# A change to a kernel

A Trainium2 kernel in Tile. Each change is traced through the code before it is run; then its result is given, and at the end why.

## The inputs

From the reference program:

~~~python
D_MODEL = 1024
BATCH = 1
SEQ = 1024
DEPTH = 1
CHUNK = 64
N_META = 16
D_MIX = D_MODEL
D_LRU = D_MIX // 2
D_ATT = D_MIX - D_LRU
N_ATT_HEADS = 4
ATT_VDIM = D_ATT // N_ATT_HEADS
ATT_QKDIM = ATT_VDIM // 2
D_QK = N_ATT_HEADS * 2 * ATT_QKDIM
ROT_DIM = ATT_QKDIM // 4
ROPE_THETA = 500000.0
N_LRU_BLOCKS = 8
LRU_BLOCK = D_LRU // N_LRU_BLOCKS
CONV_W = 4
LRU_C = 8.0
Q_BLOCK = 128
EPS = 1e-6
SUBLN_EPS = 1e-5
D_IN = 2 * D_QK + D_ATT + D_ATT + D_LRU + D_LRU
kernel_name = "hybrid_diffattn_rglru_meta_chunk_causal"
_first_inputs = setup_inputs
_narrow_inputs = setup_inputs
~~~

The reference program's inputs, by name, type and shape:

~~~text
x: float32 [1, 1024, 1024]
meta_tokens: float32 [16, 1024]
norm_w: float32 [1, 1024]
w_in: float32 [1, 1024, 3072]
conv_w: float32 [1, 4, 512]
conv_b: float32 [1, 512]
w_rgate: float32 [1, 8, 64, 64]
b_rgate: float32 [1, 512]
w_igate: float32 [1, 8, 64, 64]
b_igate: float32 [1, 512]
lru_L: float32 [1, 512]
lambda_q1: float32 [1, 64]
lambda_k1: float32 [1, 64]
lambda_q2: float32 [1, 64]
lambda_k2: float32 [1, 64]
subln_w: float32 [1, 128]
w_out: float32 [1, 1024, 1024]
final_norm_w: float32 [1024]
~~~

## The kernel

This version passes the check below. Parts that the changes do not touch are left out, as marked.

~~~python
from contextlib import ExitStack
import numpy as np
import concourse.bass as bass
import concourse.tile as tile
from concourse import mybir
from concourse._compat import with_exitstack
F32 = mybir.dt.float32
F32R = mybir.dt.float32r
F16 = mybir.dt.float16
BF16 = mybir.dt.bfloat16
AF = mybir.ActivationFunctionType
OP = mybir.AluOpType
AX = mybir.AxisListType
P = 128
NM = 16
S = 1024
T = NM + S
D = 1024
KC = D // P
NT = S // P
NH = 4
NMAP = 8
NB = 4
LAM_INIT = 0.2
EPS = 1e-6
SUBLN_EPS = 1e-5
LOG2E = 1.4426950408889634
NEG = -3.0e38
G_XL, G_GL, G_Q, G_K, G_GA, G_V = range(6)
@with_exitstack
def hybrid_layer_kernel(ctx: ExitStack, tc: tile.TileContext, xT, x, metaT, meta, w6, nwT,
                        par, wg, lamv, subw, w_out, fnw, cosT, sinT, ident, sel, bmask, out):
    nc = tc.nc
    V, A, G, PE = nc.vector, nc.scalar, nc.gpsimd, nc.tensor
    dma = nc.sync.dma_start
    const = ctx.enter_context(tc.tile_pool(name="const", bufs=1))
    big = ctx.enter_context(tc.tile_pool(name="big", bufs=1))
    dram = ctx.enter_context(tc.tile_pool(name="dram", bufs=1, space=bass.MemoryType.DRAM))
    psS = ctx.enter_context(tc.tile_pool(name="psS", bufs=2, space=bass.MemoryType.PSUM))
    psM = ctx.enter_context(tc.tile_pool(name="psM", bufs=3, space=bass.MemoryType.PSUM))
    psO = ctx.enter_context(tc.tile_pool(name="psO", bufs=1, space=bass.MemoryType.PSUM))
    ctx.enter_context(tc.manual_schedule())
    BUFS = {"X": 16, "W": 10, "raw": 6, "work": 12, "K": 4, "V": 4}
    def slot(tag, shape, dt=F32, name=None):
        return big.tile(shape, dt, tag=tag, bufs=BUFS[tag], name=name or tag)
    def cst(shape, dt=F32, name=None):
        return const.tile(shape, dt, name=name)
    def bank(shape, dt=F32, name="psm"):
        return psM.tile(shape, dt, tag="M", name=name)
    def two_banks():
        return psS.tile([P, S], F32, tag="S", name="pss")
    bg = []
    credit = [0.0]
    chains = []
    def chain(g):
        chains.append(g)
    def tick(us):
        for g in list(chains):
            if next(g, "end") == "end":
                chains.remove(g)
        credit[0] = min(credit[0] + us, 4.0)
        while bg and bg[0][0] <= credit[0]:
            c, f = bg.pop(0)
            credit[0] -= c
            if f is None:
                break
            f()
    def later(*items):
        bg.extend(items)
    def soon(*items):
        bg[0:0] = items
    CH = 1.3
    nw = cst([P, KC], name="nw")
    dma(nw, nwT)
    xs, wt = {}, {}
    f2 = {g: cst([P, KC], name=f"f2_{g}") for g in (G_Q, G_K, G_V)}
    ss = cst([P, NT + 1], name="ss")
    V.memset(ss, 1.0)
    def xk(hl, h, k):
        return xs[hl, h, k // 2][:, k % 2, :]
    def load_x(k, h):
        c = slice(h * 512, (h + 1) * 512)
        if k % 2 == 0:
            for hl in range(2):
                xs[hl, h, k // 2] = slot("X", [P, 2, 512], F32R, name="xs")
        r = slot("work", [P, 512], name="xraw")
        dma(r, xT[k * P:(k + 1) * P, c])
        hi, lo = xk(0, h, k), xk(1, h, k)
        A.activation(hi, r, AF.Copy, scale=nw[:, k:k + 1])
        V.scalar_tensor_tensor(lo, r, nw[:, k:k + 1], hi.bitcast(F32), op0=OP.mult, op1=OP.subtract)
    raws = {}
    def fetch_w(g, k):
        r = raws[g, k] = slot("raw", [P, 512], name="wraw")
        dma(r, w6[g, k * P:(k + 1) * P, :])
    def split_w(g, k):
        r = raws.pop((g, k))
        w = slot("W", [P, 2, 512], F32R, name="w")
        A.activation(w[:, 0, :], r, AF.Copy)
        if g in f2:
            A.activation(w[:, 1, :], r, AF.Square, scale=nw[:, k:k + 1], accum_out=f2[g][:, k:k + 1])
        V.tensor_tensor(w[:, 1, :], r, w[:, 0, :].bitcast(F32), op=OP.subtract)
        wt[g, k] = w
    def load_xt(t):
        n = P if t < NT else NM
        r = slot("work", [n, D], name="xt")
        dma(r, x[t * P:(t + 1) * P, :] if t < NT else meta)
        A.activation(r, r, AF.Square, accum_out=ss[:n, t:t + 1])
    def fm_step(ps, g, b, k, h):
        w = wt[g, k]
        c = slice(b * P, (b + 1) * P)
        PE.matmul(ps, w[:, 0, c], xk(0, h, k), start=(k == 0), stop=False)
        PE.matmul(ps, w[:, 0, c], xk(1, h, k), start=False, stop=False)
        PE.matmul(ps, w[:, 1, c], xk(0, h, k), start=False, stop=(k == KC - 1))
    def fm_block(g, b):
        ps = two_banks()
        for k in range(KC):
            for h in range(2):
                fm_step(ps[:, h * 512:(h + 1) * 512], g, b, k, h)
            yield ps
    def tm_step(ps, g, t, k):
        h, c = t // 4, slice(t % 4 * P, (t % 4 + 1) * P)
        w = wt[g, k]
        PE.matmul(ps, xk(0, h, k)[:, c], w[:, 0, :], start=(k == 0), stop=False)
        PE.matmul(ps, xk(1, h, k)[:, c], w[:, 0, :], start=False, stop=False)
        PE.matmul(ps, xk(0, h, k)[:, c], w[:, 1, :], start=False, stop=(k == KC - 1))
    def meta_mm(ps, g, k):
        PE.matmul(ps, xm[:, k, :], wt[g, k][:, 0, :], start=(k == 0), stop=False)
        PE.matmul(ps, xm[:, k, :], wt[g, k][:, 1, :], start=False, stop=(k == KC - 1))
    def meta_rows(ps):
        m = slot("raw", [2 * NM, 512], name="mrows")
        A.copy(m, ps)
        return m
    def meta_cols(m):
        ps = bank([P, 4, NM], name="psmc")
        for b in range(4):
            PE.matmul(ps[:, b, :], m[:, b * P:(b + 1) * P], sl[:, 0:NM], start=True, stop=True)
        mc = cst([P, 4, NM], name="mcol")
        V.tensor_copy(mc, ps)
        return mc
    def head_start(k):
        fetch_w(G_XL, k)
        split_w(G_XL, k)
        load_x(k, 0)
        load_x(k, 1)
    pxa, pxb = two_banks(), two_banks()
    px6, px7, px8 = (bank([P, 512], name="psx") for _ in range(3))
    px9 = psO.tile([P, 512], F32, tag="O", name="psx4")
# ... lines 148 to 203 left out
    rstd = cst([P, NT + 1], name="rstd")
    V.tensor_scalar(ss, ss, 1.0 / D, EPS, op0=OP.mult, op1=OP.add)
    G.tensor_tensor(rstd, ss, pw[:, :NT + 1], op=OP.pow)
    r_d = dram.tile([1, T], F32, name="r_d")
    rt = r_d.tensor
    dma(bass.AP(tensor=rt, offset=r_d.offset, ap=[[1, NM], [1, 1]]), rstd[:NM, NT:NT + 1])
    dma(bass.AP(tensor=rt, offset=r_d.offset + NM, ap=[[1, P], [P, NT]]), rstd[:, 0:NT])
    Rb = slot("V", [P, T], name="Rb")
    dma(Rb, bass.AP(tensor=rt, offset=r_d.offset, ap=[[0, P], [1, T]]))
    def last_two(b):
        for k in (KC - 2, KC - 1):
            for h in range(2):
                fm_step(halves[b][h], G_XL, b, k, h)
    XL = [slot("work", [P, T], name="XL") for _ in range(NB)]
    def xl_evac(b):
        if b < 2:
            V.tensor_tensor(XL[b][:, NM:], (pxa, pxb)[b], Rb[:, NM:], op=OP.mult)
        else:
            for h in range(2):
                s = slice(NM + h * 512, NM + (h + 1) * 512)
                V.tensor_tensor(XL[b][:, s], halves[b][h], Rb[:, s], op=OP.mult)
# ... lines 225 to 250 left out
    V.tensor_tensor(lnsw, lnsw, nlam, op=OP.max)
    V.tensor_scalar(lnsw, lnsw, float(T), 1.0, op0=OP.mult, op1=OP.add)
# ... lines 253 to 255 left out
    V.tensor_scalar(z, e, 2.0, None, op0=OP.add)
    V.reciprocal(z, z)
    V.tensor_tensor(z, z, e, op=OP.mult)
    z2 = cst([P, NB], name="spz2")
    V.tensor_tensor(z2, z, z, op=OP.mult)
# ... lines 261 to 263 left out
        V.tensor_tensor(sp4, sp4, z2, op=OP.mult)
        V.tensor_scalar(sp4, sp4, 1.0 / c, None, op0=OP.add)
    V.scalar_tensor_tensor(sp4, sp4, 2.0, z, op0=OP.mult, op1=OP.mult)
    V.scalar_tensor_tensor(sp4, nL, 0.0, sp4, op0=OP.max, op1=OP.add)
    V.tensor_scalar(sp4, sp4, 4.0, None, op0=OP.mult)
    wgr = slot("V", [P, NB, 2, P], name="wgr")
    dma(wgr, wg)
    cosR = slot("K", [P, T], name="cosR")
    dma(cosR, cosT)
    sinR = slot("K", [P, T], name="sinR")
# ... lines 274 to 280 left out
    def xl_meta():
        mc = meta_cols(mrx)
        for b in range(NB):
            V.tensor_tensor(XL[b][:, 0:NM], mc[:, b, :], Rb[:, 0:NM], op=OP.mult)
    sc = cst([P, 3], name="sc")
    isc = cst([P, 3], name="isc")
    def f16_scale(g):
        j = {G_Q: 0, G_K: 1, G_V: 2}[g]
        ps = bank([P, KC], name="psf")
        PE.matmul(ps, ones, f2[g], start=True, stop=True)
        f = cst([P, 1], name=f"f{g}")
        V.tensor_reduce(f, ps, axis=AX.X, op=OP.add)
        V.tensor_scalar(f, f, 2.0 ** -80, 2.0 ** -20, op0=OP.max, op1=OP.mult)
        G.tensor_tensor(sc[:, j:j + 1], f, pw[:, 0:1], op=OP.pow)
        V.reciprocal(isc[:, j:j + 1], sc[:, j:j + 1])
    lru_d = dram.tile([P, NB, 2, S], F32R, name="lru_d")
    L = [{} for _ in range(NB)]
    def lru_conv(b):
        xx = XL[b]
        def init():
            c = L[b]["c"] = slot("work", [P, T], name="xc")
            A.activation(c, xx, AF.Identity, scale=pr[:, b, 3:4], bias=pr[:, b, 4:5])
        def tap(j):
            c, o = L[b]["c"], 3 - j
            V.scalar_tensor_tensor(c[:, o:], xx[:, :T - o], pr[:, b, j:j + 1], c[:, o:],
                                   op0=OP.mult, op1=OP.add)
        later((0, init), (1.2, lambda: tap(2)), (1.2, lambda: tap(1)), (1.2, lambda: tap(0)))
    def lru_split(b):
        def hi():
            L[b]["ch"] = slot("K", [P, S], F32R, name="xch")
            L[b]["cl"] = slot("K", [P, S], F32R, name="xcl")
            A.copy(L[b]["ch"], L[b]["c"][:, NM:])
        def lo():
            V.tensor_tensor(L[b]["cl"], L[b]["c"][:, NM:], L[b]["ch"].bitcast(F32), op=OP.subtract)
        later((0, hi), (1.15, lo))
    def lru_gates(b):
        def gate(j, h):
            ch, cl = L[b]["ch"], L[b]["cl"]
            if h == 0:
                L[b]["ti"[j]] = slot("work", [P, T], name=f"gate{j}")
            r, bias = L[b]["ti"[j]], pr[:, b, 5 + j:6 + j]
            if h == 2:
                ps = bank([P, NM], name="psgm")
                PE.matmul(ps, wgr[:, b, j, :], L[b]["c"][:, 0:NM], start=True, stop=True)
                A.activation(r[:, 0:NM], ps, AF.Sigmoid, bias=bias)
                return
            ps = bank([P, 512], name="psg")
            s = slice(h * 512, (h + 1) * 512)
            PE.matmul(ps, wgh[:, b, j, :], ch[:, s], start=True, stop=False)
            PE.matmul(ps, wgh[:, b, j, :], cl[:, s], start=False, stop=False)
            PE.matmul(ps, wgl[:, b, j, :], ch[:, s], start=False, stop=True)
            A.activation(r[:, NM + h * 512:NM + (h + 1) * 512], ps, AF.Sigmoid, bias=bias)
        def tanh():
            t = L[b]["t"]
            A.activation(t, t, AF.Tanh, scale=sp4[:, b:b + 1])
            a = L[b]["a"] = slot("work", [P, T], name="a")
            A.activation(a, t, AF.Identity, bias=1.0)
        for j in range(2):
            for h in range(3):
                later((0, lambda j=j, h=h: gate(j, h)), (0, None))
        later((0, tanh))
    def lru_decay(b):
        def rec(q):
            s = slice(q * 208, (q + 1) * 208)
            V.reciprocal(L[b]["a"][:, s], L[b]["a"][:, s])
        def ic():
            V.tensor_tensor(L[b]["i"], L[b]["i"], L[b]["c"], op=OP.mult)
        later(*[(1.35, lambda q=q: rec(q)) for q in range(5)], (1.15, ic))
    def lru_scan(b):
        def root():
            A.activation(L[b]["t"], L[b]["t"], AF.Sqrt, scale=2.0 ** 116, bias=e16)
        def mult():
            t = L[b]["t"]
            V.scalar_tensor_tensor(t, t, 2.0 ** -57, L[b]["a"], op0=OP.mult, op1=OP.mult)
            A.activation(L[b]["a"], L[b]["a"], AF.Identity, scale=2.0, bias=mone)
        def drive():
            t, i = L[b]["t"], L[b]["i"]
            V.tensor_tensor(t[:, 1:], t[:, 1:], i[:, 1:], op=OP.mult)
            V.tensor_copy(t[:, 0:1], i[:, 0:1])
        def scan():
            V.tensor_tensor_scan(L[b]["i"], L[b]["a"], L[b]["t"], 0.0, op0=OP.mult, op1=OP.add)
        return [(0, root), (1.2, mult), (1.2, drive), (1.15, scan)]
    def gl_evac(b, ps):
        def scale():
            g = L[b]["g"] = slot("work", [P, S], name="gl")
            V.tensor_tensor(g, ps, Rb[:, NM:], op=OP.mult)
            sg = L[b]["s"] = slot("work", [P, S], name="gls")
            A.activation(sg, g, AF.Sigmoid)
        def silu():
            V.tensor_tensor(L[b]["g"], L[b]["g"], L[b]["s"], op=OP.mult)
        return [(1.13, scale)], [(1.13, silu)]
    def lru_out(b):
        def mul():
            g = L[b]["g"]
            V.tensor_tensor(g, g, L[b]["i"][:, NM:], op=OP.mult)
            yh = L[b]["yh"] = slot("work", [P, S], F32R, name="yh")
            A.copy(yh, g)
            nc.gpsimd.dma_start(lru_d[:, b, 0, :], yh)
        def lo():
            yl = slot("work", [P, S], F32R, name="yl")
            V.tensor_tensor(yl, L[b]["g"], L[b]["yh"].bitcast(F32), op=OP.subtract)
            nc.gpsimd.dma_start(lru_d[:, b, 1, :], yl)
        later((1.13, mul), (1.13, lo))
    qk_d = {G_Q: dram.tile([NMAP, P, S], F16, name="q_d"), G_K: dram.tile([NMAP, P, T], F16, name="k_d")}
    def qk_evac(g, b, ps):
        n0 = NM if g == G_Q else 0
        n = T - n0
        j = 0 if g == G_Q else 1
        d = qk_d[g]
        B = {}
        def rope0():
            B["f"], B["tmp"] = slot("work", [P, n], name="qk"), slot("work", [P, n], name="ropet")
            V.tensor_tensor(B["f"][:, NM - n0:], ps, cosR[:, NM:], op=OP.mult)
        def rope1(a):
            o, i = slice(a, a + 64), slice(64 - a, 128 - a)
            V.tensor_tensor(B["tmp"][o, NM - n0:], ps[i], sinR[i, NM:], op=OP.mult)
        def rope2():
            f, tmp = B["f"], B["tmp"]
            if g == G_K:
                m = kst["mc"]
                V.tensor_tensor(f[:, 0:NM], m[:, 0, :], cosR[:, 0:NM], op=OP.mult)
                for a in (0, 64):
                    o, i = slice(a, a + 64), slice(64 - a, 128 - a)
                    V.tensor_tensor(tmp[o, 0:NM], m[i, 0, :], sinR[i, 0:NM], op=OP.mult)
            V.tensor_tensor(f, f, tmp, op=OP.add)
        def scale():
            f = B["f"] = slot("work", [P, n], name="qk")
            V.tensor_tensor(f[:, NM - n0:], ps, Rb[:, NM:], op=OP.mult)
            if g == G_K:
                V.tensor_tensor(f[:, 0:NM], kst["mc"][:, b, :], Rb[:, 0:NM], op=OP.mult)
        def store(hl, o):
            if b == 0:
                for half in range(2):
                    nc.gpsimd.dma_start(d[:, hl * 64 + half * 8:hl * 64 + half * 8 + 8, :],
                                        o[half * 64:(half + 1) * 64, :])
            else:
                r0 = hl * 64 + 16 * b
                nc.gpsimd.dma_start(d[:, r0:r0 + 16, :], o)
        def hi():
            h = B["h"] = slot("work", [P, n], F16, name="f16h")
            A.activation(h, B["f"], AF.Copy, scale=sc[:, j:j + 1])
            store(0, h)
        def lo():
            o = slot("work", [P, n], F16, name="f16l")
            V.scalar_tensor_tensor(o, B["f"], sc[:, j:j + 1], B["h"], op0=OP.mult, op1=OP.subtract)
            store(1, o)
        if b == 0:
            first = [(1.15, rope0), (1.15, lambda: rope1(0)), (1.15, lambda: rope1(64))]
            if g == G_K:
                first += [(0, None), (0.2, k_meta)]
            first.append((1.15, rope2))
        else:
            first = [(1.15, scale)]
        return first + [(0, hi), (1.2, lo)]
    kst = {}
    def k_meta():
        ps = bank([P, 4, NM], name="psmc")
        m = kst["rows"]
        for b in range(4):
            PE.matmul(ps[:, b, :], m[:, b * P:(b + 1) * P], sl[:, 0:NM], start=True, stop=True)
        kst["mc"] = cst([P, 4, NM], name="mcol")
        V.tensor_copy(kst["mc"], ps)
    def tables():
        V.tensor_tensor(cosR, cosR, Rb, op=OP.mult)
        V.tensor_tensor(sinR, sinR, Rb, op=OP.mult)
    def gate_weights():
        nonlocal wgh, wgl
        wgh = slot("V", [P, NB, 2, P], F32R, name="wgh")
        wgl = slot("V", [P, NB, 2, P], F32R, name="wgl")
        A.copy(wgh, wgr)
        V.tensor_tensor(wgl, wgr, wgh.bitcast(F32), op=OP.subtract)
        V.tensor_copy(idh, idf)
    def masks():
        V.memset(mask, 0.0)
        V.memset(mask[0:64, T - 64:], NEG)
    def run_group(g, nxt, evac):
        plan = {}
        for k in range(KC):
            at = 16 + 5 + 2 * k if k < 2 else 24 + k - 2
            plan.setdefault(at, []).append((0.6, lambda k=k: split_w(nxt, k)))
            plan.setdefault(at - 5, []).append((0, lambda k=k: fetch_w(nxt, k)))
        n = 0
        for b in range(4):
            for ps in fm_block(g, b):
                soon(*plan.get(n, []))
                n += 1
                tick(CH)
            evac(b, ps)
    wgh = wgl = None
    later((0.6, xl_meta), (2.3, tables), (1.15, gate_weights))
    lru_conv(0)
    lru_split(0)
    lru_conv(1)
    lru_gates(0)
    later((0.6, masks))
    lru_split(1)
    lru_conv(2)
# ... lines 478 to 481 left out
    lru_decay(1)
    later(*lru_scan(0))
    later(*lru_scan(1))
    def k_evac(b, ps):
        if b == 0:
            f16_scale(G_K)
            psm = bank([2 * NM, 512], name="psmr")
            for k in range(KC):
                meta_mm(psm, G_K, k)
            kst["rows"] = meta_rows(psm)
        soon(*qk_evac(G_K, b, ps))
    run_group(G_K, G_GL, k_evac)
    def g_evac(b, ps):
        first, second = gl_evac(b, ps)
        soon(*first)
        bg[min(len(bg), 3):min(len(bg), 3)] = second
        if b == 0:
            lru_out(0)
            lru_gates(2)
            lru_split(3)
        if b == 1:
            lru_out(1)
            lru_decay(2)
            lru_gates(3)
            later(*lru_scan(2))
        if b == 2:
            lru_out(2)
            lru_decay(3)
            later(*lru_scan(3))
        if b == 3:
            lru_out(3)
    run_group(G_GL, G_Q, g_evac)
    def q_evac(b, ps):
        if b == 0:
            f16_scale(G_Q)
        soon(*qk_evac(G_Q, b, ps))
    run_group(G_Q, G_V, q_evac)
    K = []
    def load_k():
        for m in range(0, NMAP, 2):
            kt = slot("K", [P, 2, T], F16, name="kst")
            dma(kt, qk_d[G_K][m:m + 2].rearrange("m p t -> p m t"))
            K.extend([kt[:, 0, :], kt[:, 1, :]])
    esc = cst([P, 1], name="esc")
    nesc = cst([P, 1], name="nesc")
    rsv = cst([P, NT + 1], name="rsv")
    vt = {}
    def v_tile(t):
        ps = bank([P, 512], name="psv")
        for k in range(KC):
            tm_step(ps, G_V, t, k)
            if k % 2 and k < KC - 1:
                yield
        if t // 2 not in vt:
            vt[t // 2] = slot("V", [P, 2, 2, 512], F16, name="v")
        d = vt[t // 2]
        A.activation(d[:, t % 2, 0, :], ps, AF.Copy, scale=rsv[:, t:t + 1])
        V.scalar_tensor_tensor(d[:, t % 2, 1, :], ps, rsv[:, t:t + 1], d[:, t % 2, 0, :],
                               op0=OP.mult, op1=OP.subtract)
        yield
    ga_d = dram.tile([NT, P, 512], F32, name="ga_d")
    def ga_tile(t):
        ps = bank([P, 512], name="psga")
        for k in range(KC):
            tm_step(ps, G_GA, t, k)
            if k % 2 and k < KC - 1:
                yield
        g = slot("raw", [P, 512], name="ga")
        A.activation(g, ps, AF.Copy, scale=rstd[:, t:t + 1])
        nc.gpsimd.dma_start(ga_d[t], g)
        ga_done.append(t)
        yield
    gates = {}
    ga_done = []
    def silu_gates(ts):
        while len(ga_done) < NT:
            yield
        gs = []
        for t in ts:
            g = slot("W", [P, 2, NH, P], name="gate")
            dma(g, ga_d[t - 1:t + 1].rearrange("t p (h d) -> p t h d", h=NH))
            gs.append(g)
        for _ in range(4):
            yield
        sgs = []
        for g in gs:
            sg = slot("W", [P, 2, NH, P], name="gsig")
            A.activation(sg, g, AF.Sigmoid)
            sgs.append(sg)
        yield
        for t, g, sg in zip(ts, gs, sgs):
            V.tensor_tensor(g, g, sg, op=OP.mult)
            gates[t], gates[t - 1] = g[:, 1], g[:, 0]
    vm = cst([P, 2, 512], F16, name="vm")
    def v_meta():
        ps = bank([2 * NM, 512], name="psmr")
        for k in range(KC):
            meta_mm(ps, G_V, k)
            if k % 4 == 3:
                yield
        m = meta_rows(ps)
        bm = slot("raw", [P, 512], name="bm")
        dma(bm, bmask)
        yield
        yield
        yield
        ps1 = bank([P, 1], name="psvr")
        PE.matmul(ps1, sl[0:NM, :], rsv[0:NM, NT:NT + 1], start=True, stop=True)
        rr = cst([P, 1], name="rr")
        V.tensor_copy(rr, ps1)
        ps = bank([P, 512], name="psvm")
        PE.matmul(ps, sl, m, start=True, stop=True)
        V.scalar_tensor_tensor(bm, ps, rr, bm, op0=OP.mult, op1=OP.mult)
        V.tensor_copy(vm[:, 0, :], bm)
        V.tensor_tensor(vm[:, 1, :], bm, vm[:, 0, :], op=OP.subtract)
        yield
    QT = {}
    def load_q(i):
        q = slot("work", [P, 2, NMAP, P], F16, name="qt")
        c = slice(i * P, (i + 1) * P)
        d = qk_d[G_Q]
        dma(q[:, 0], d[:, :, c].rearrange("m p t -> p m t"))
        dma(q[0:64, 1], d[:, 64:128, c].rearrange("m p t -> p m t"))
        dma(q[64:128, 1], d[:, 0:64, c].rearrange("m p t -> p m t"))
        QT[i] = q
    st = {}
    order = [(i, h) for i in range(NT - 1, -1, -1) for h in range(NH)]
    def begin(i):
        n = NM + P * (i + 1)
        d = st[i] = dict(n=n, k0=NM if n > 1024 else 0,
                         sm=cst([P, 2, NH], name=f"sums{i}"), mx=cst([P, 2, NH], name=f"mx{i}"),
                         rec=cst([P, 2, NH], name=f"rec{i}"),
                         wm=const.tile([P, 2, NH, NM], F16, tag="wm", bufs=3, name="wm"),
# ... lines 615 to 629 left out
        ps = two_banks()
# ... lines 631 to 636 left out
        V.tensor_tensor_reduce(out=e[:, k0:n], in0=ps[:, 0:n - k0], in1=mask[:, T - n + k0:],
                               op0=OP.add, op1=OP.max, scale=1.0, scalar=NEG, accum_out=mx)
# ... lines 639 to 641 left out
        V.tensor_scalar(mx, mx, nesc, lnsw, op0=OP.mult, op1=OP.add)
        A.activation(e[:, 0:n], e[:, 0:n], AF.Exp, scale=esc, bias=mx, accum_out=d["sm"][:, a, h:h + 1])
        d["e"][h, a] = e
    def combine(i, h):
        d = st[i]
        n = d["n"]
        e0, e1 = d["e"][h, 0], d["e"][h, 1]
        V.reciprocal(d["rec"][:, :, h], d["sm"][:, :, h])
        rat = d["mx"][:, 1, h:h + 1]
        V.scalar_tensor_tensor(rat, d["rec"][:, 1, h:h + 1], nlam, d["sm"][:, 0, h:h + 1],
                               op0=OP.mult, op1=OP.mult)
        V.scalar_tensor_tensor(e0[:, 0:n], e1[:, 0:n], rat, e0[:, 0:n], op0=OP.mult, op1=OP.add)
    def halve(i, h):
        d = st[i]
        n, e0 = d["n"], d["e"][h, 0]
        w = slot("work", [P, 2, T], F16, name="w16")
        V.tensor_copy(w[:, 0, 0:n], e0[:, 0:n])
        V.tensor_tensor(w[:, 1, 0:n], e0[:, 0:n], w[:, 0, 0:n], op=OP.subtract)
        G.tensor_copy(d["wm"][:, :, h, :], w[:, :, 0:NM])
        d["w"][h] = w
    def transposes(i, h, hl):
        d = st[i]
        w, nb = d["w"][h], i + 1
        if hl == 0:
            d["wT"][h] = slot("work", [P, 2, NT, P], F16, name="wT")
        pt = bank([P, 1024], F16, name="pt")
        for b in range(nb):
            PE.transpose(pt[:, b * P:(b + 1) * P], w[:, hl, NM + b * P:NM + (b + 1) * P], idh)
        A.copy(d["wT"][h][:, hl].rearrange("p b q -> p (b q)")[:, 0:nb * P], pt[:, 0:nb * P])
    def weighted(i, h):
        d = st[i]
        nb = i + 1
        if h == 0:
            d["O"] = psO.tile([P, 512], F32, tag="O", name="O")
        O, wT = d["O"], d["wT"][h]
        c = slice(h * P, (h + 1) * P)
        for b in range(nb):
            v = vt[b // 2]
            PE.matmul(O[:, c], wT[:, 0, b, :], v[:, b % 2, 0, c], start=(b == 0 and h == 0), stop=False)
            PE.matmul(O[:, c], wT[:, 0, b, :], v[:, b % 2, 1, c], start=False, stop=False)
            PE.matmul(O[:, c], wT[:, 1, b, :], v[:, b % 2, 0, c], start=False, stop=False)
    def meta_t(i):
        d = st[i]
        pt = bank([P, P], F16, name="ptm")
        PE.transpose(pt, d["wm"].rearrange("p a h k -> p (a h k)"), idh)
        d["mT"] = const.tile([P, P], F16, tag="mT", bufs=2, name="mT")
        A.copy(d["mT"], pt)
    def meta_weighted(i):
        d = st[i]
        O, mT = d["O"], d["mT"]
        PE.matmul(O, mT, vm[:, 0, :], start=False, stop=False)
        PE.matmul(O, mT, vm[:, 1, :], start=False, stop=True)
    def finish(i):
        d = st[i]
        O = d["O"]
        r0 = d["rec"][:, 0, :]
        V.tensor_scalar(r0, r0, isc[:, 2:3], None, op0=OP.mult)
        o = slot("raw", [P, NH, P], name="o")
        A.copy(o.rearrange("p h d -> p (h d)"), O)
        yield
        so = d["sm"][:, 0, :]
        sq = const.tile([P, P], BF16, tag="sq", bufs=1, name="sq")
        for h in range(NH):
            A.activation(sq, o[:, h, :], AF.Square, scale=r0[:, h:h + 1], accum_out=so[:, h:h + 1])
        yield
        yield
        V.tensor_scalar(so, so, 1.0 / P, SUBLN_EPS, op0=OP.mult, op1=OP.add)
        G.tensor_tensor(so, so, pw[:, 0:NH], op=OP.pow)
        yield
        while i not in gates:
            yield
        g = gates[i]
        V.tensor_tensor(r0, r0, so, op=OP.mult)
        for h in range(NH):
            V.scalar_tensor_tensor(o[:, h, :], o[:, h, :], r0[:, h:h + 1], g[:, h, :],
                                   op0=OP.mult, op1=OP.mult)
        while len(wo) < KC or len(in_proj) >= 2:
            yield
        in_proj.append(i)
        proj_loads(i)
        yield
        pa = bank([P, NH, P], name="pa")
        for h in range(NH):
            PE.transpose(pa[:, h, :], o[:, h, :], idf)
        at = slot("W", [P, 2, NH, P], F32R, name="at")
        A.copy(at[:, 0], pa)
        V.tensor_tensor(at[:, 1], pa, at[:, 0].bitcast(F32), op=OP.subtract)
        d["at"] = at
        yield
        fill.append(out_proj(i))
    wo = {}
    def load_wo(ks, need):
        while len(ga_done) < need:
            yield
        for k in ks:
            r = slot("W", [P, D], name="woraw")
            dma(r, w_out[k * P:(k + 1) * P, :])
            yield
            yield
            h = slot("X", [P, D], F32R, name="woh")
            l = slot("X", [P, D], F32R, name="wol")
            wo[k] = (h, l)
            if k < NH:
                A.activation(h, r, AF.Copy, scale=sw8)
                yield
                V.scalar_tensor_tensor(l, r, sw8, h.bitcast(F32), op0=OP.mult, op1=OP.subtract)
            else:
                A.copy(h, r)
                yield
                V.tensor_tensor(l, r, h.bitcast(F32), op=OP.subtract)
    fn = []
    in_proj = []
    s2 = cst([P, NT, 2], name="s2")
    V.memset(s2, 0.0)
    def proj_loads(i):
        d = st[i]
        d["lr"] = slot("W", [P, NB, 2, P], F32R, name="lr")
        nc.gpsimd.dma_start(d["lr"], lru_d[:, :, :, i * P:(i + 1) * P])
        d["xr"] = slot("W", [P, D], name="xres")
        dma(d["xr"], x[i * P:(i + 1) * P, :])
    def out_proj(i):
        d = st[i]
        at, lr, xr = d["at"], d["lr"], d["xr"]
        for hf in range(2):
            s = slice(hf * 512, (hf + 1) * 512)
            ps = bank([P, 512], name="pso")
            for n, k in enumerate(list(range(NH, KC)) + list(range(NH))):
                if k < NH:
                    lh, ll = at[:, 0, k, :], at[:, 1, k, :]
                else:
                    lh, ll = lr[:, k - NH, 0, :], lr[:, k - NH, 1, :]
                wh, wl = wo[k]
                PE.matmul(ps, lh, wh[:, s], start=(n == 0), stop=False)
                PE.matmul(ps, ll, wh[:, s], start=False, stop=False)
                PE.matmul(ps, lh, wl[:, s], start=False, stop=(n == KC - 1))
                if n % 2 and n < KC - 1:
                    yield
            V.tensor_tensor(xr[:, s], xr[:, s], ps, op=OP.add)
            A.activation(ps, xr[:, s], AF.Square, accum_out=s2[:, i, hf:hf + 1])
            if hf == 0:
                yield
        chain(final_norm(i))
        yield
    def final_norm(i):
        xr, t = st[i]["xr"], s2[:, i, 0:1]
        V.tensor_tensor(t, t, s2[:, i, 1:2], op=OP.add)
        V.tensor_scalar(t, t, 1.0 / D, EPS, op0=OP.mult, op1=OP.add)
        G.tensor_tensor(t, t, pw[:, 0:1], op=OP.pow)
        yield
        for hf in range(2):
            s = slice(hf * 512, (hf + 1) * 512)
            V.scalar_tensor_tensor(xr[:, s], xr[:, s], t, fn[hf], op0=OP.mult, op1=OP.mult)
        yield
        dma(out[i * P:(i + 1) * P, :], xr)
        in_proj.remove(i)
    fill = []
    def run_fill(n):
        while n > 0 and fill:
            try:
                next(fill[0])
                tick(CH)
                n -= 1
            except StopIteration:
                fill.pop(0)
    def scales():
        f16_scale(G_V)
        V.tensor_tensor(esc, isc[:, 0:1], isc[:, 1:2], op=OP.mult)
        V.tensor_scalar(esc, esc, 0.125, None, op0=OP.mult)
        V.tensor_scalar(nesc, esc, -1.0, None, op0=OP.mult)
        V.tensor_scalar(rsv, rstd, sc[:, 2:3], None, op0=OP.mult)
    def ga_split(k):
        split_w(G_GA, k)
        if k < 6:
            fetch_w(G_GA, k + 2)
    def last_v(t):
        fetch_w(G_GA, 0)
        fetch_w(G_GA, 1)
        n = 0
        for _ in v_tile(t):
            yield
            for k in (2 * n, 2 * n + 1):
                soon((0.6, lambda k=k: ga_split(k)))
            n += 1
    for t in range(NT - 1):
        fill.append(v_tile(t))
    fill.append(v_meta())
    fill.append(last_v(NT - 1))
    for t in range(NT - 1, -1, -1):
        fill.append(ga_tile(t))
    run_fill(2)
    load_k()
    run_fill(1)
    scales()
    load_q(NT - 1)
    run_fill(9)
    NS = len(order)
    PF = [8, 8, 9] + [5] * 5 + [4] * 3 + [3] * 40
    PROJ = 11
    for s in range(NS + 4):
        n = PF[s]
        f1, f2_, f3 = (n + 2) // 3, (n + 1) // 3, n // 3
        cur = order[s] if s < NS else None
        com = order[s - 1] if 0 <= s - 1 < NS else None
        tra = order[s - 2] if 0 <= s - 2 < NS else None
        wei = order[s - 3] if 0 <= s - 3 < NS else None
        if s == PROJ - 3:
            chain(load_wo((4, 5, 6, 7), 4))
        if s == PROJ - 1:
            chain(silu_gates((7, 5)))
        if s == PROJ:
            chain(load_wo((0, 2), NT))
            chain(load_wo((1, 3), NT))
            for hf in range(2):
                fn.append(slot("raw", [P, 512], name="fn"))
                dma(fn[hf], bass.AP(tensor=fnw.tensor, offset=fnw.offset + hf * 512, ap=[[0, P], [1, 512]]))
        if s == PROJ + 8:
            chain(silu_gates((3, 1)))
        if cur:
            i, h = cur
            if h == 0:
                begin(i)
            scores(i, h, 0)
            if h == 0 and i > 0:
                load_q(i - 1)
        run_fill(f1)
        if tra:
            transposes(*tra, 0)
# ... lines 869 to 890 left out
_INS = ["xT", "x", "metaT", "meta", "w6", "nwT", "par", "wg", "lamv", "subw", "w_out", "fnw",
# ... lines 892 to 925 left out
def kernel(**inputs):
# ... lines 927 to 931 left out
    for name in _INS:
        a = np.ascontiguousarray(arrs[name])
        arrays[f"in_{name}_dram"] = a
        args.append(nc.dram_tensor(f"in_{name}_dram", a.shape, mybir.dt.from_np(a.dtype),
                                   kind="ExternalInput").ap())
    args.append(nc.dram_tensor("out_0_dram", (S, D), F32, kind="ExternalOutput").ap())
# ... lines 938 to 942 left out
~~~

## The check

Each version is built for the chip and then run in the instruction-level simulator with its race detector on. The run must end, and the outputs must be finite and agree with the reference within bounds. A version can fail by a data race, a semaphore race, a deadlock, NaN or inf, wrong values, a read of memory that it has not written, or a refusal by the build. The simulator fills memory that was never written with NaN and refuses most reads of bytes that still belong to an earlier tile. Tile gives a tile its slot at its first write; tiles of one tag take their slots in the order in which the code first writes them, while other ready work may be reordered; a deadlock over slots is found when the kernel is built.

## Change 1, to the kernel above

~~~diff
--- before.py
+++ after.py
@@ -56,8 +56,11 @@
         chains.append(g)
     def tick(us):
         for g in list(chains):
-            if next(g, "end") == "end":
+            c = next(g, "end")
+            if c == "end":
                 chains.remove(g)
+            else:
+                credit[0] -= c or 0
         credit[0] = min(credit[0] + us, 4.0)
         while bg and bg[0][0] <= credit[0]:
             c, f = bg.pop(0)
@@ -92,14 +95,18 @@
     def fetch_w(g, k):
         r = raws[g, k] = slot("raw", [P, 512], name="wraw")
         dma(r, w6[g, k * P:(k + 1) * P, :])
-    def split_w(g, k):
+    def split_steps(g, k):
         r = raws.pop((g, k))
-        w = slot("W", [P, 2, 512], F32R, name="w")
+        w = wt[g, k] = slot("W", [P, 2, 512], F32R, name="w")
         A.activation(w[:, 0, :], r, AF.Copy)
         if g in f2:
             A.activation(w[:, 1, :], r, AF.Square, scale=nw[:, k:k + 1], accum_out=f2[g][:, k:k + 1])
+        yield 0
         V.tensor_tensor(w[:, 1, :], r, w[:, 0, :].bitcast(F32), op=OP.subtract)
-        wt[g, k] = w
+        yield 0.6
+    def split_w(g, k):
+        for _ in split_steps(g, k):
+            pass
     def load_xt(t):
         n = P if t < NT else NM
         r = slot("work", [n, D], name="xt")
@@ -312,7 +319,7 @@
             A.copy(L[b]["ch"], L[b]["c"][:, NM:])
         def lo():
             V.tensor_tensor(L[b]["cl"], L[b]["c"][:, NM:], L[b]["ch"].bitcast(F32), op=OP.subtract)
-        later((0, hi), (1.15, lo))
+        later((0, hi), (0, None), (1.15, lo))
     def lru_gates(b):
         def gate(j, h):
             ch, cl = L[b]["ch"], L[b]["cl"]
@@ -361,53 +368,58 @@
             V.tensor_tensor_scan(L[b]["i"], L[b]["a"], L[b]["t"], 0.0, op0=OP.mult, op1=OP.add)
         return [(0, root), (1.2, mult), (1.2, drive), (1.15, scan)]
     def gl_evac(b, ps):
-        def scale():
-            g = L[b]["g"] = slot("work", [P, S], name="gl")
-            V.tensor_tensor(g, ps, Rb[:, NM:], op=OP.mult)
-            sg = L[b]["s"] = slot("work", [P, S], name="gls")
-            A.activation(sg, g, AF.Sigmoid)
-        def silu():
-            V.tensor_tensor(L[b]["g"], L[b]["g"], L[b]["s"], op=OP.mult)
-        return [(1.13, scale)], [(1.13, silu)]
+        g = L[b]["g"] = slot("work", [P, S], name="gl")
+        V.tensor_tensor(g, ps, Rb[:, NM:], op=OP.mult)
+        sg = slot("work", [P, S], name="gls")
+        A.activation(sg, g, AF.Sigmoid)
+        yield 1.15
+        yield 0
+        V.tensor_tensor(g, g, sg, op=OP.mult)
+        yield 1.15
     def lru_out(b):
-        def mul():
+        def steps():
             g = L[b]["g"]
             V.tensor_tensor(g, g, L[b]["i"][:, NM:], op=OP.mult)
-            yh = L[b]["yh"] = slot("work", [P, S], F32R, name="yh")
+            yh = slot("work", [P, S], F32R, name="yh")
             A.copy(yh, g)
             nc.gpsimd.dma_start(lru_d[:, b, 0, :], yh)
-        def lo():
+            yield 1.15
+            yield 0
             yl = slot("work", [P, S], F32R, name="yl")
-            V.tensor_tensor(yl, L[b]["g"], L[b]["yh"].bitcast(F32), op=OP.subtract)
+            V.tensor_tensor(yl, g, yh.bitcast(F32), op=OP.subtract)
             nc.gpsimd.dma_start(lru_d[:, b, 1, :], yl)
-        later((1.13, mul), (1.13, lo))
+            yield 1.15
+        later((0, lambda: chain(steps())))
     qk_d = {G_Q: dram.tile([NMAP, P, S], F16, name="q_d"), G_K: dram.tile([NMAP, P, T], F16, name="k_d")}
     def qk_evac(g, b, ps):
         n0 = NM if g == G_Q else 0
         n = T - n0
         j = 0 if g == G_Q else 1
         d = qk_d[g]
-        B = {}
-        def rope0():
-            B["f"], B["tmp"] = slot("work", [P, n], name="qk"), slot("work", [P, n], name="ropet")
-            V.tensor_tensor(B["f"][:, NM - n0:], ps, cosR[:, NM:], op=OP.mult)
-        def rope1(a):
-            o, i = slice(a, a + 64), slice(64 - a, 128 - a)
-            V.tensor_tensor(B["tmp"][o, NM - n0:], ps[i], sinR[i, NM:], op=OP.mult)
-        def rope2():
-            f, tmp = B["f"], B["tmp"]
+        f = slot("work", [P, n], name="qk")
+        if b == 0:
+            tmp = slot("work", [P, n], name="ropet")
+            V.tensor_tensor(f[:, NM - n0:], ps, cosR[:, NM:], op=OP.mult)
+            yield 1.15
+            for a in (0, 64):
+                o, i = slice(a, a + 64), slice(64 - a, 128 - a)
+                V.tensor_tensor(tmp[o, NM - n0:], ps[i], sinR[i, NM:], op=OP.mult)
+                yield 1.15
             if g == G_K:
+                k_meta()
                 m = kst["mc"]
                 V.tensor_tensor(f[:, 0:NM], m[:, 0, :], cosR[:, 0:NM], op=OP.mult)
                 for a in (0, 64):
                     o, i = slice(a, a + 64), slice(64 - a, 128 - a)
                     V.tensor_tensor(tmp[o, 0:NM], m[i, 0, :], sinR[i, 0:NM], op=OP.mult)
             V.tensor_tensor(f, f, tmp, op=OP.add)
-        def scale():
-            f = B["f"] = slot("work", [P, n], name="qk")
+        else:
             V.tensor_tensor(f[:, NM - n0:], ps, Rb[:, NM:], op=OP.mult)
             if g == G_K:
                 V.tensor_tensor(f[:, 0:NM], kst["mc"][:, b, :], Rb[:, 0:NM], op=OP.mult)
+        h = slot("work", [P, n], F16, name="f16h")
+        A.activation(h, f, AF.Copy, scale=sc[:, j:j + 1])
+        yield 1.3
         def store(hl, o):
             if b == 0:
                 for half in range(2):
@@ -416,22 +428,12 @@
             else:
                 r0 = hl * 64 + 16 * b
                 nc.gpsimd.dma_start(d[:, r0:r0 + 16, :], o)
-        def hi():
-            h = B["h"] = slot("work", [P, n], F16, name="f16h")
-            A.activation(h, B["f"], AF.Copy, scale=sc[:, j:j + 1])
-            store(0, h)
-        def lo():
-            o = slot("work", [P, n], F16, name="f16l")
-            V.scalar_tensor_tensor(o, B["f"], sc[:, j:j + 1], B["h"], op0=OP.mult, op1=OP.subtract)
-            store(1, o)
-        if b == 0:
-            first = [(1.15, rope0), (1.15, lambda: rope1(0)), (1.15, lambda: rope1(64))]
-            if g == G_K:
-                first += [(0, None), (0.2, k_meta)]
-            first.append((1.15, rope2))
-        else:
-            first = [(1.15, scale)]
-        return first + [(0, hi), (1.2, lo)]
+        store(0, h)
+        yield 0
+        l = slot("work", [P, n], F16, name="f16l")
+        V.scalar_tensor_tensor(l, f, sc[:, j:j + 1], h, op0=OP.mult, op1=OP.subtract)
+        store(1, l)
+        yield 1.25
     kst = {}
     def k_meta():
         ps = bank([P, 4, NM], name="psmc")
@@ -453,16 +455,23 @@
     def masks():
         V.memset(mask, 0.0)
         V.memset(mask[0:64, T - 64:], NEG)
-    def run_group(g, nxt, evac):
+    def pair_block(g, p):
+        ps = two_banks()
+        for k in range(KC):
+            for t in range(2):
+                tm_step(ps[:, t * 512:(t + 1) * 512], g, 2 * p + t, k)
+            yield ps
+    def run_group(g, nxt, evac, block=fm_block):
         plan = {}
         for k in range(KC):
             at = 16 + 5 + 2 * k if k < 2 else 24 + k - 2
-            plan.setdefault(at, []).append((0.6, lambda k=k: split_w(nxt, k)))
-            plan.setdefault(at - 5, []).append((0, lambda k=k: fetch_w(nxt, k)))
+            plan.setdefault(at, []).append(lambda k=k: chain(split_steps(nxt, k)))
+            plan.setdefault(at - 5, []).append(lambda k=k: fetch_w(nxt, k))
         n = 0
         for b in range(4):
-            for ps in fm_block(g, b):
-                soon(*plan.get(n, []))
+            for ps in block(g, b):
+                for f in plan.get(n, []):
+                    f()
                 n += 1
                 tick(CH)
             evac(b, ps)
@@ -489,12 +498,10 @@
             for k in range(KC):
                 meta_mm(psm, G_K, k)
             kst["rows"] = meta_rows(psm)
-        soon(*qk_evac(G_K, b, ps))
+        chain(qk_evac(G_K, b, ps))
     run_group(G_K, G_GL, k_evac)
     def g_evac(b, ps):
-        first, second = gl_evac(b, ps)
-        soon(*first)
-        bg[min(len(bg), 3):min(len(bg), 3)] = second
+        chain(gl_evac(b, ps))
         if b == 0:
             lru_out(0)
             lru_gates(2)
@@ -514,8 +521,21 @@
     def q_evac(b, ps):
         if b == 0:
             f16_scale(G_Q)
-        soon(*qk_evac(G_Q, b, ps))
-    run_group(G_Q, G_V, q_evac)
+        chain(qk_evac(G_Q, b, ps))
+    run_group(G_Q, G_GA, q_evac)
+    ga_d = dram.tile([NT, P, 512], F32, name="ga_d")
+    def ga_evac(p, ps):
+        def steps():
+            for t in (2 * p, 2 * p + 1):
+                x2 = ps[:, t % 2 * 512:(t % 2 + 1) * 512]
+                sg = slot("raw", [P, 512], name="gsig")
+                A.activation(sg, x2, AF.Sigmoid, scale=rstd[:, t:t + 1])
+                yield 0
+                V.scalar_tensor_tensor(sg, x2, rstd[:, t:t + 1], sg, op0=OP.mult, op1=OP.mult)
+                dma(ga_d[t], sg)
+                yield 0.65
+        chain(steps())
+    run_group(G_GA, G_V, ga_evac, pair_block)
     K = []
     def load_k():
         for m in range(0, NMAP, 2):
@@ -526,52 +546,23 @@
     nesc = cst([P, 1], name="nesc")
     rsv = cst([P, NT + 1], name="rsv")
     vt = {}
+    def v_evac(t, ps):
+        if t // 2 not in vt:
+            vt[t // 2] = slot("V", [P, 2, 2, 512], F16, name="v")
+        d = vt[t // 2]
+        A.activation(d[:, t % 2, 0, :], ps, AF.Copy, scale=rsv[:, t:t + 1])
+        V.scalar_tensor_tensor(d[:, t % 2, 1, :], ps, rsv[:, t:t + 1], d[:, t % 2, 0, :],
+                               op0=OP.mult, op1=OP.subtract)
     def v_tile(t):
         ps = bank([P, 512], name="psv")
         for k in range(KC):
             tm_step(ps, G_V, t, k)
             if k % 2 and k < KC - 1:
                 yield
-        if t // 2 not in vt:
-            vt[t // 2] = slot("V", [P, 2, 2, 512], F16, name="v")
-        d = vt[t // 2]
-        A.activation(d[:, t % 2, 0, :], ps, AF.Copy, scale=rsv[:, t:t + 1])
-        V.scalar_tensor_tensor(d[:, t % 2, 1, :], ps, rsv[:, t:t + 1], d[:, t % 2, 0, :],
-                               op0=OP.mult, op1=OP.subtract)
-        yield
-    ga_d = dram.tile([NT, P, 512], F32, name="ga_d")
-    def ga_tile(t):
-        ps = bank([P, 512], name="psga")
-        for k in range(KC):
-            tm_step(ps, G_GA, t, k)
-            if k % 2 and k < KC - 1:
-                yield
-        g = slot("raw", [P, 512], name="ga")
-        A.activation(g, ps, AF.Copy, scale=rstd[:, t:t + 1])
-        nc.gpsimd.dma_start(ga_d[t], g)
-        ga_done.append(t)
-        yield
-    gates = {}
-    ga_done = []
-    def silu_gates(ts):
-        while len(ga_done) < NT:
-            yield
-        gs = []
-        for t in ts:
-            g = slot("W", [P, 2, NH, P], name="gate")
-            dma(g, ga_d[t - 1:t + 1].rearrange("t p (h d) -> p t h d", h=NH))
-            gs.append(g)
-        for _ in range(4):
-            yield
-        sgs = []
-        for g in gs:
-            sg = slot("W", [P, 2, NH, P], name="gsig")
-            A.activation(sg, g, AF.Sigmoid)
-            sgs.append(sg)
-        yield
-        for t, g, sg in zip(ts, gs, sgs):
-            V.tensor_tensor(g, g, sg, op=OP.mult)
-            gates[t], gates[t - 1] = g[:, 1], g[:, 0]
+        v_evac(t, ps)
+        v_done.append(t)
+        yield
+    v_done = []
     vm = cst([P, 2, 512], F16, name="vm")
     def v_meta():
         ps = bank([2 * NM, 512], name="psmr")
@@ -696,6 +687,8 @@
         O = d["O"]
         r0 = d["rec"][:, 0, :]
         V.tensor_scalar(r0, r0, isc[:, 2:3], None, op0=OP.mult)
+        g = slot("raw", [P, NH, P], name="gate")
+        dma(g, ga_d[i].rearrange("p (h d) -> p h d", h=NH))
         o = slot("raw", [P, NH, P], name="o")
         A.copy(o.rearrange("p h d -> p (h d)"), O)
         yield
@@ -708,18 +701,18 @@
         V.tensor_scalar(so, so, 1.0 / P, SUBLN_EPS, op0=OP.mult, op1=OP.add)
         G.tensor_tensor(so, so, pw[:, 0:NH], op=OP.pow)
         yield
-        while i not in gates:
-            yield
-        g = gates[i]
+        yield
         V.tensor_tensor(r0, r0, so, op=OP.mult)
         for h in range(NH):
             V.scalar_tensor_tensor(o[:, h, :], o[:, h, :], r0[:, h:h + 1], g[:, h, :],
                                    op0=OP.mult, op1=OP.mult)
-        while len(wo) < KC or len(in_proj) >= 2:
+        yield
+        yield
+        while i not in res_done or len(in_proj) >= 3:
             yield
         in_proj.append(i)
-        proj_loads(i)
-        yield
+        d["xr"] = slot("W", [P, D], name="res")
+        dma(d["xr"], res_d[i])
         pa = bank([P, NH, P], name="pa")
         for h in range(NH):
             PE.transpose(pa[:, h, :], o[:, h, :], idf)
@@ -728,14 +721,13 @@
         V.tensor_tensor(at[:, 1], pa, at[:, 0].bitcast(F32), op=OP.subtract)
         d["at"] = at
         yield
-        fill.append(out_proj(i))
+        fill.append(out_att(i))
     wo = {}
-    def load_wo(ks, need):
-        while len(ga_done) < need:
-            yield
+    def load_wo(ks):
         for k in ks:
             r = slot("W", [P, D], name="woraw")
             dma(r, w_out[k * P:(k + 1) * P, :])
+            yield
             yield
             yield
             h = slot("X", [P, D], F32R, name="woh")
@@ -748,54 +740,69 @@
             else:
                 A.copy(h, r)
                 yield
-                V.tensor_tensor(l, r, h.bitcast(F32), op=OP.subtract)
+                G.tensor_tensor(l, r, h.bitcast(F32), op=OP.subtract)
     fn = []
     in_proj = []
+    res_done = []
     s2 = cst([P, NT, 2], name="s2")
     V.memset(s2, 0.0)
-    def proj_loads(i):
-        d = st[i]
-        d["lr"] = slot("W", [P, NB, 2, P], F32R, name="lr")
-        nc.gpsimd.dma_start(d["lr"], lru_d[:, :, :, i * P:(i + 1) * P])
-        d["xr"] = slot("W", [P, D], name="xres")
-        dma(d["xr"], x[i * P:(i + 1) * P, :])
-    def out_proj(i):
-        d = st[i]
-        at, lr, xr = d["at"], d["lr"], d["xr"]
+    res_d = dram.tile([NT, P, D], F32, name="res_d")
+    lr, xr = {}, {}
+    def lru_loads(t):
+        lr[t] = slot("W", [P, NB, 2, P], F32R, name="lr")
+        nc.gpsimd.dma_start(lr[t], lru_d[:, :, :, t * P:(t + 1) * P])
+        xr[t] = slot("W", [P, D], name="xres")
+        dma(xr[t], x[t * P:(t + 1) * P, :])
+    def half_product(ps, lhs, ks, s):
+        for n, k in enumerate(ks):
+            lh, ll = lhs(k)
+            wh, wl = wo[k]
+            PE.matmul(ps, lh, wh[:, s], start=(n == 0), stop=False)
+            PE.matmul(ps, ll, wh[:, s], start=False, stop=False)
+            PE.matmul(ps, lh, wl[:, s], start=False, stop=(n == 3))
+            if n == 1:
+                yield
+    def out_lru(t):
+        r, l = xr[t], lr[t]
+        if t > 0:
+            lru_loads(t - 1)
         for hf in range(2):
             s = slice(hf * 512, (hf + 1) * 512)
-            ps = bank([P, 512], name="pso")
-            for n, k in enumerate(list(range(NH, KC)) + list(range(NH))):
-                if k < NH:
-                    lh, ll = at[:, 0, k, :], at[:, 1, k, :]
-                else:
-                    lh, ll = lr[:, k - NH, 0, :], lr[:, k - NH, 1, :]
-                wh, wl = wo[k]
-                PE.matmul(ps, lh, wh[:, s], start=(n == 0), stop=False)
-                PE.matmul(ps, ll, wh[:, s], start=False, stop=False)
-                PE.matmul(ps, lh, wl[:, s], start=False, stop=(n == KC - 1))
-                if n % 2 and n < KC - 1:
-                    yield
-            V.tensor_tensor(xr[:, s], xr[:, s], ps, op=OP.add)
-            A.activation(ps, xr[:, s], AF.Square, accum_out=s2[:, i, hf:hf + 1])
-            if hf == 0:
-                yield
-        chain(final_norm(i))
-        yield
+            ps = bank([P, 512], name="psol")
+            yield from half_product(ps, lambda k: (l[:, k - NH, 0, :], l[:, k - NH, 1, :]), range(NH, KC), s)
+            V.tensor_tensor(r[:, s], r[:, s], ps, op=OP.add)
+            yield
+        dma(res_d[t], r)
+        res_done.append(t)
+    def out_att(i):
+        d = st[i]
+        at, r = d["at"], d["xr"]
+        for hf in range(2):
+            s = slice(hf * 512, (hf + 1) * 512)
+            ps = bank([P, 512], name="psoa")
+            yield from half_product(ps, lambda k: (at[:, 0, k, :], at[:, 1, k, :]), range(NH), s)
+            V.tensor_tensor(r[:, s], r[:, s], ps, op=OP.add)
+            A.activation(ps, r[:, s], AF.Square, accum_out=s2[:, i, hf:hf + 1])
+            if hf == 1:
+                chain(final_norm(i))
+            yield
     def final_norm(i):
-        xr, t = st[i]["xr"], s2[:, i, 0:1]
+        r, t = st[i]["xr"], s2[:, i, 0:1]
+        yield
         V.tensor_tensor(t, t, s2[:, i, 1:2], op=OP.add)
         V.tensor_scalar(t, t, 1.0 / D, EPS, op0=OP.mult, op1=OP.add)
         G.tensor_tensor(t, t, pw[:, 0:1], op=OP.pow)
         yield
         for hf in range(2):
             s = slice(hf * 512, (hf + 1) * 512)
-            V.scalar_tensor_tensor(xr[:, s], xr[:, s], t, fn[hf], op0=OP.mult, op1=OP.mult)
-        yield
-        dma(out[i * P:(i + 1) * P, :], xr)
+            V.scalar_tensor_tensor(r[:, s], r[:, s], t, fn[hf], op0=OP.mult, op1=OP.mult)
+        yield
+        dma(out[i * P:(i + 1) * P, :], r)
         in_proj.remove(i)
     fill = []
     def run_fill(n):
+        if not fill:
+            tick(CH)
         while n > 0 and fill:
             try:
                 next(fill[0])
@@ -809,34 +816,31 @@
         V.tensor_scalar(esc, esc, 0.125, None, op0=OP.mult)
         V.tensor_scalar(nesc, esc, -1.0, None, op0=OP.mult)
         V.tensor_scalar(rsv, rstd, sc[:, 2:3], None, op0=OP.mult)
-    def ga_split(k):
-        split_w(G_GA, k)
-        if k < 6:
-            fetch_w(G_GA, k + 2)
-    def last_v(t):
-        fetch_w(G_GA, 0)
-        fetch_w(G_GA, 1)
-        n = 0
-        for _ in v_tile(t):
-            yield
-            for k in (2 * n, 2 * n + 1):
-                soon((0.6, lambda k=k: ga_split(k)))
-            n += 1
-    for t in range(NT - 1):
+    def wo_rest():
+        lru_loads(NT - 1)
+        yield
+        chain(load_wo((0, 2)))
+        chain(load_wo((1, 3)))
+        for hf in range(2):
+            fn.append(slot("raw", [P, 512], name="fn"))
+            dma(fn[hf], bass.AP(tensor=fnw.tensor, offset=fnw.offset + hf * 512, ap=[[0, P], [1, 512]]))
+    load_k()
+    load_q(NT - 1)
+    scales()
+    for p in range(2):
+        for ps in pair_block(G_V, p):
+            tick(CH)
+        v_evac(2 * p, ps[:, 0:512])
+        v_evac(2 * p + 1, ps[:, 512:])
+    chain(load_wo((4, 5, 6, 7)))
+    for t in range(4, NT):
         fill.append(v_tile(t))
     fill.append(v_meta())
-    fill.append(last_v(NT - 1))
+    fill.append(wo_rest())
     for t in range(NT - 1, -1, -1):
-        fill.append(ga_tile(t))
-    run_fill(2)
-    load_k()
-    run_fill(1)
-    scales()
-    load_q(NT - 1)
-    run_fill(9)
+        fill.append(out_lru(t))
     NS = len(order)
-    PF = [8, 8, 9] + [5] * 5 + [4] * 3 + [3] * 40
-    PROJ = 11
+    PF = [5, 5, 5] + [4] * 9 + [3] * 4 + [2] * 40
     for s in range(NS + 4):
         n = PF[s]
         f1, f2_, f3 = (n + 2) // 3, (n + 1) // 3, n // 3
@@ -844,18 +848,6 @@
         com = order[s - 1] if 0 <= s - 1 < NS else None
         tra = order[s - 2] if 0 <= s - 2 < NS else None
         wei = order[s - 3] if 0 <= s - 3 < NS else None
-        if s == PROJ - 3:
-            chain(load_wo((4, 5, 6, 7), 4))
-        if s == PROJ - 1:
-            chain(silu_gates((7, 5)))
-        if s == PROJ:
-            chain(load_wo((0, 2), NT))
-            chain(load_wo((1, 3), NT))
-            for hf in range(2):
-                fn.append(slot("raw", [P, 512], name="fn"))
-                dma(fn[hf], bass.AP(tensor=fnw.tensor, offset=fnw.offset + hf * 512, ap=[[0, P], [1, 512]]))
-        if s == PROJ + 8:
-            chain(silu_gates((3, 1)))
         if cur:
             i, h = cur
             if h == 0:
~~~

### Trace

1. Hunks in diff order.
 - `tick`: chain yields are deducted from `credit`.
 - `split_steps`: tags W and raw; the low half moves one tick later; `wt` is set earlier.
 - `lru_split`: a pause before `lo` (tag K).
 - `gl_evac`, `lru_out`, `qk_evac`: become generators (tag work, DRAM `lru_d`, `q_d`, `k_d`).
 - `pair_block`, `run_group(block=)`: tag S, two banks per tile.
 - `ga_evac`: raw tiles, DRAM `ga_d`, silu straight from PSUM; `ga_tile` and `silu_gates` go.
 - `v_evac`: tag V.
 - `finish`: raw `gate`, W tile `res` from `res_d`.
 - `load_wo`: no wait on `ga_done`, one more yield, low half on GpSimd.
 - `lru_loads`, `out_lru`, `out_att`, `final_norm`: the projection in two halves through `res_d`.
 - `run_fill`, `wo_rest`, prologue, `PF`: new order.

2. W in `run_group`. Splits start at n = 21, 23, 24, ..., 29. Are there more than 10 live? The old group holds 8, and k = 0, 1 take the two spare. At n = 24 the block has already emitted its last k = 0 matmuls before the `yield ps`, so k = 2 takes that slot; at n = 29, k = 7 takes the slot of k = 5. The low half of k = 7 comes at tick 30, before the next group's first matmul at n = 32. `f2` is complete before `f16_scale`, after the next group's block 0 or in `scales()`.

3. raw, 6 slots. Fetches come at 16, 18, 19, ..., 24. At n = 24 `fetch_w(nxt, 7)` is emitted before the tick that subtracts for k = 1, so it waits for that V instruction. Can this close a cycle? The subtraction needs raw 1 and the ScalarE work of tick 23, neither queued behind that DMA. The DMA waits, then goes. In the GA group `gsig` adds a tile at ticks 17 and 19 (p = 1). Each is freed by its own store to `ga_d`, and the next fetches wait at most on a store or subtraction whose inputs are already queued. No cycle.

4. `tick` accounting. Bare yields return None, hence `c or 0`. Negative credit only delays `bg`. Must anything in `bg` precede a chain? `tables` is second in the list at 0.6 + 2.3, and K's first evacuation follows 8 ticks (10.4 of credit), so `cosR` is scaled before `qk_evac` reads it. `k_meta` sets `kst["mc"]` at the fourth tick after block 0; block 1's evacuation starts 8 ticks after block 0's.

5. Could `lru_out` read `g` before the silu multiplication? `gl_evac` multiplies at its third tick. `lru_out(b)` goes to the back of `bg`, behind `lru_scan` and decays costing many ticks: for b = 0 the queue, about 45 in printed items, is only about three quarters spent; for b = 3 `lru_decay(3)` and `lru_scan(3)` stand ahead. Order holds, and the scan that gives `L[b]["i"]` also precedes.

6. work, 12 slots. A tight printed point is near Q block 2: `c`, `g`, `t`, `i` of block 3, `g`, `t`, `i`, `a` of block 2, then `f`, `h`, `l` make 11, and `a` of block 3 makes 12. It fits with nothing spare. Lines 478 to 481 are left out, so the exact count during the K group cannot be formed. `qk_evac` holds at most three tiles at a time there, for roughly as many instructions as the old `soon` items.

7. Is `bg` drained before attention? Printed work up to the end of Q is about 130 against 96 ticks × 1.3 = 125; the GA group adds 41.6 and uses about 10. The remainder, even with the pauses in `lru_gates`, ends in the GA group. So `load_k` finds the K slots of `xch` and `cosR` past their last reader, and `vt` those of `Rb` and `wgh`.

8. PSUM in `pair_block` and `ga_evac`. The halves `t * 512` are separate 2 KiB banks, each with its own `start=(k == 0)`, which matches the zero region the Trainium skill's PSUM page gives. `ga_evac` reads its tile for four ticks; the tile of that slot two blocks on comes at least 8 ticks later. `x2` is the only PSUM input of `V.scalar_tensor_tensor`; `sg` is SBUF, so the one-PSUM-input limit of that page is kept. The last GA chain runs in the ticks of V's first pair.

9. X slots. `load_wo((4, 5, 6, 7))` needs 8 of 16 while `v_tile(4..7)` still reads the h = 1 tiles. The 8 tiles with h = 0 had their last readers in V pairs 0 and 1 (t = 0..3), and `v_meta` reads `xm`. Exactly 8 are free. The earlier version likewise took one half's 8 tiles while the other was in use, so allocation by free slot is exercised already. `wo_rest` comes after `v_tile(7)`, which frees the rest.

10. Are `wo` entries written before the matmuls read them? k = 4..7 take 4 ticks each, 16 in all; `out_lru(7)` starts after 4 × 4 + 6 + 1 = 23 ticks. k = 0..3 start near tick 24 and end near 32; `out_att` comes after the 32 steps of `out_lru`. The low half uses `G.tensor_tensor` on `l, r, h`, all SBUF, so the Trainium skill's ban on GpSimd with PSUM is not met. GpSimd reads r while ScalarE and VectorE do not touch `l`, and the dependency on `h` is tracked.

11. W in the tail: up to two `lr`/`xres` pairs (4), plus `res` and `at` for each member of `in_proj`. Two members are in by step 13, when `out_lru` ends; a third makes 6. The two `woraw` have gone by tick 32, before `finish(7)` gets there. The peak stays within 10. `raw`: 2 for `fn`, plus `gate` and `o` for at most two overlapping `finish` (eight resumes each): 6.

12. Does `finish` end? `res_done` gets t after `dma(res_d[t], r)`, at the generator's end, so the later read of `res_d[i]` is emitted after its write; `final_norm` removes i from `in_proj`. Fill needs 55 + 32 = 87 steps; `PF` over 36 gives 103. With `fill` empty `run_fill` now ticks, so chains advance. `lru_d` is written long before `lru_loads(7)`. Lines 869 to 890, with the final drain, are not printed.

13. Values: silu becomes x·rstd·sigmoid(x·rstd), as before. The projection adds x, then the LRU half, then the attention half, which changes only the fp32 summation order. `s2` is written for both halves before `final_norm` adds them.

14. Weighed: no certain fault found. The riskiest new access is the `woh` write into X slots while V tiles 4 to 7 are still running; it is closed by `for p in range(2)` with `pair_block(G_V, p)` placed before `chain(load_wo((4, 5, 6, 7)))`. The remaining doubt is a slot deadlock in work or raw. The forecast is a pass.

Verdict before the run: it passes the check (chance of passing: 71 in 100).

### Result

The version deadlocked.

~~~text
DeadlockException: Deadlock detected!
Tile gsig_1907 (needed by I-1908, InstActivation from kernel.py::532) is waiting for a slot of tag 'raw' of pool 'big' (bufs=6); all of that tag's slots are held by wraw_1854, wraw_1864, wraw_1872, wraw_1883, wraw_1892, wraw_1904.
If the tiles on a line above must be live at the same time, raise bufs= for their tag or give some of them another tag.
  line 930, in kernel: with tile.TileContext(nc) as tc:
~~~

## Trying a fix

The message says `gsig_1907` cannot get a `raw` slot for I-1908 because six `wraw` tiles hold them. Fetches come at n = 16, 18, 19, ..., 24. At n = 24 the fetch of k = 7 takes the slot that k = 1 gives up, leaving k = 2..7. The chain that `ga_evac(2)` added after n = 23 stands before the new `split_steps` chain of k = 2. Its sigmoid is thus queued first on ScalarE, while the only slot due next needs k = 2's ScalarE copy and then its subtraction at tick 25. `gsig` in `raw`, from the change, closes the cycle. A repair must leave a slot at ticks 24 and 26. A seventh slot costs SBUF; merely reordering the chains leaves VectorE's order blocking at tick 25. Fetching three ticks ahead lowers the peak.

~~~diff
--- before.py
+++ after.py
@@ -467,5 +467,5 @@
             at = 16 + 5 + 2 * k if k < 2 else 24 + k - 2
             plan.setdefault(at, []).append(lambda k=k: chain(split_steps(nxt, k)))
-            plan.setdefault(at - 5, []).append(lambda k=k: fetch_w(nxt, k))
+            plan.setdefault(at - 3, []).append(lambda k=k: fetch_w(nxt, k))
         n = 0
         for b in range(4):
~~~

Fetches now fall at 18, 20, 21, ..., 26. At tick 24 k = 1..5 plus `gsig` make six; at 25 k = 2..6 plus `gsig` make six; at 26 k = 3..7 plus the second `gsig` make six. Each allocation relies only on releases already emitted. The other groups hold fewer raw tiles. The count has no spare, and an overflow in work or a slot fault in the unprinted drain, hidden until now, remains the main risk. Chance of passing: 72 in 100.

The patched version passed the check.

The run confirms that fetching three ticks ahead ends the deadlock in the build and gives a version that passes the check; the patched version was not run on a chip. It cures the fault and gives up two ticks of fetch lead in each `run_group` call. "merely reordering the chains leaves VectorE's order blocking at tick 25" is false: with split 2 ahead of `ga_evac(2)`, its subtraction also comes first there. A free slot at tick 24 is thus not the only way out: the chain order was another place to mend, though no run here tests it.

## Why change 1 failed

Under `manual_schedule`, a tile may wait for a slot only if neither the instruction that frees it, nor anything that instruction needs, is queued behind the waiting instruction. Here the freeing subtraction is on VectorE, but the ScalarE copy it needs stands behind the waiting sigmoid. ScalarE is a strict FIFO in the Trainium skill's PSUM page; that the builder keeps the traced order under `manual_schedule` is inferred from the message. In the earlier kernel `run_group` handled no G_GA evacuation, and `ga_split` fetched only two weights ahead.

On a chip. The build stops while the instructions are being ordered, so no program exists and nothing reaches a chip.

The trace in hindsight. Step 3 went wrong: "In the GA group `gsig` adds a tile at ticks 17 and 19 (p = 1)". Those are the ticks of the multiplications; the tiles come at 16 and 18. More seriously, p = 2 was never run, although its first tile falls in tick 24, the tick that the step itself had named for fetch 7.

The step then asked only whether a fetch could wait on an earlier store or subtraction, never whether `gsig` could wait on a later one. "No cycle" was therefore false, and step 14's "no certain fault found" inherited it, leaving raw as a mere doubt. Step 8 treated `ga_evac` only for PSUM. The raw count in step 11 concerns a later phase.

Two smaller slips did not decide the result. Step 5's "about 45 in printed items" is wrong as written: the printed items queued before the K group sum to about 33, and the rest could only stand in lines 478 to 481, which are left out; step 7's printed total of about 130 needs the same lines. Steps 1 and 10 put the low half of `load_wo` on GpSimd without a limit, but only k = 4 to 7 go there; for `k < NH` it stays `V.scalar_tensor_tensor`.

To carry over. When a change makes a new evacuation share a tag with a prefetch, count the live tiles at every evacuation's tick. Where the tag is full, check that neither the instruction freeing the next slot nor anything it depends on, on whatever engine, is held up behind the waiting one.
